# A change to a kernel

A Trainium2 kernel in Tile. Each change is traced through the code before it is run; then its result is given, and at the end why.

## The inputs

From the reference program:

~~~python
D_MODEL = 1024
BATCH = 1
SEQ = 256
DEPTH = 2
N_MIXERS = 2
N_HEADS = 16
HEAD_DIM = D_MODEL // N_HEADS
MOBA_BLOCK = 256
MOBA_TOPK = 3
Q_CHUNK = 32
ROPE_THETA = 10000.0
CONV_WIDTH = 3
D_FF = 2816
RMS_EPS = 1e-6
NEG_INF = -1e30
N_CONV_LAYERS = (DEPTH + 1) // 2
N_ATTN_LAYERS = DEPTH // 2
kernel_name = "hybrid_shortconv_moba_convffn"
_drawn_inputs = setup_inputs
def setup_inputs(seed: int = 0) -> dict:
    key = jax.random.key(seed)
    ks = jax.random.split(key, 16)
    D = D_MODEL
    f32 = jnp.float32
    def nrm(k, shape, scale):
        return jax.random.normal(k, shape, dtype=f32) * scale
    return {
        "x": nrm(ks[0], (BATCH, SEQ, D), 1.0),
        "mix_norm": 1.0 + nrm(ks[1], (DEPTH, D), 0.02),
        "sc_w_in": nrm(ks[2], (N_CONV_LAYERS, D, 3 * D), D ** -0.5),
        "sc_w_conv": nrm(ks[3], (N_CONV_LAYERS, CONV_WIDTH, D), CONV_WIDTH ** -0.5),
        "sc_w_out": nrm(ks[4], (N_CONV_LAYERS, D, D), D ** -0.5),
        "moba_w_qkv": nrm(ks[5], (N_ATTN_LAYERS, D, 3 * D), D ** -0.5),
        "moba_w_o": nrm(ks[6], (N_ATTN_LAYERS, D, D), D ** -0.5),
        "ffn_norm": 1.0 + nrm(ks[7], (DEPTH, D), 0.02),
        "ffn_w_up": nrm(ks[8], (DEPTH, D, 2 * D_FF), D ** -0.5),
        "ffn_w_conv": nrm(ks[9], (DEPTH, CONV_WIDTH, 2 * D_FF), CONV_WIDTH ** -0.5),
        "ffn_w_down": nrm(ks[10], (DEPTH, D_FF, D), D_FF ** -0.5),
        "final_norm": 1.0 + nrm(ks[11], (D,), 0.02),
    }
def setup_inputs(seed=0):
    import zlib
    import numpy as np
    out = dict(_drawn_inputs(seed))
    spreads = {}
    factors = {'ffn_norm': 3.469, 'final_norm': 2.827}
    for name, (base, spread) in spreads.items():
        noise = np.random.default_rng([zlib.crc32(name.encode()), seed]).standard_normal(out[name].shape)
        drawn = base * np.exp(spread * noise) if base else spread * noise
        out[name] = __import__('jax').numpy.asarray(drawn.astype(out[name].dtype))
    for name, factor in factors.items():
        out[name] = (out[name] * factor).astype(out[name].dtype)
    return out
~~~

## The kernel

This version passes the check below. Lines that stand in the diff are not repeated here, as marked.

~~~python
from contextlib import ExitStack
import numpy as np
import concourse.bass as bass
import concourse.tile as tile
from concourse import mybir
from concourse._compat import with_exitstack
F32 = mybir.dt.float32
F32R = mybir.dt.float32r
AF = mybir.ActivationFunctionType
ALU = mybir.AluOpType
P = 128
D = 1024
T = 256
DFF = 2816
NH = 16
HD = 64
ND = D // P
NF = DFF // P
# ... lines 19 to 34 stand in the diff
    for layer in range(2):
        if layer == 1:
            plan += [("v", h, c) for h in range(2) for c in range(4)]
            for p in range(ND):
                plan += [("q", p), ("k", p)]
            plan += [("o", p) for p in range(ND)]
        for j in range(NF):
            plan += [("up", layer, 0, j), ("up", layer, 1, j)]
            if j >= LAG_FFN:
                plan.append(("down", layer, j - LAG_FFN))
        plan += [("down", layer, j) for j in range(NF - LAG_FFN, NF)]
    return plan
# ... lines 47 to 130 stand in the diff
            S.activation(xh, xslice(m), AF.Copy, scale=gain(i, m))
            V.scalar_tensor_tensor(
# ... lines 133 to 150 stand in the diff
            E.matmul(ps[:, 0, :], ones, nm.acc[:, h, :], start=h == 0, stop=h == 1)
        if cols:
            for t in range(2):
                for h in range(2):
                    E.matmul(
                        ps[:, 1, t : t + 1],
                        nm.acc[:, h, t * P : (t + 1) * P],
                        ones[:, 0:1],
                        start=False,
                        stop=h == 1,
                        skip_group_check=True,
                    )
        n = T + 2 if cols else T
        rms = ap_.tile([P, T + 2], F32, name=f"rms{i}", tag="rms", bufs=1)
        ss = ps.rearrange("p a t -> p (a t)")[:, :n]
        mean = ap_.tile([P, T + 2], F32, name=f"mean{i}", tag="mean", bufs=1)
        V.tensor_scalar(mean[:, :n], ss, 1.0 / D, EPS, op0=ALU.mult, op1=ALU.add)
        S.activation(rms[:, :n], mean[:, :n], AF.Sqrt)
        nm.r = ap_.tile([P, T + 2], F32, name=f"rstd{i}", tag="rstd", bufs=2)
        V.reciprocal(nm.r[:, :n], rms[:, :n])
# ... lines 171 to 199 stand in the diff
        def add(self, key, a, first, last, ms=range(ND)):
            wh, wl = unit(key)
            for m in ms:
                s = slice(m * P, (m + 1) * P)
                passes(
                    self.b[m // 2][:, m % 2, :],
                    (wh[:, s], wl[:, s]),
                    a,
# ... lines 208 to 293 stand in the diff
            wh, wl = unit(("v", half, c))
            for k2 in range(2):
                k = 2 * c + k2
                s = slice(k2 * 512, (k2 + 1) * 512)
                for t in range(2):
                    ts_ = slice(t * P, (t + 1) * P)
                    dst = vps[t].rearrange("p a t -> p (a t)")
                    kw = {"skip_group_check": True}
# ... lines 302 to 417 stand in the diff
            )
        (nc.sync if pair % 2 else nc.scalar).dma_start(out[:, 2 * pair : 2 * pair + 2, :], o)
def shape_constants():
    half = HD // 2
    inv = np.float32(10000.0) ** (-np.arange(half, dtype=np.float32) / np.float32(half))
    ang = np.arange(T, dtype=np.float32)[:, None] * inv.astype(np.float32)[None, :]
    cos, sin = np.cos(ang).T, np.sin(ang).T
    c4 = np.concatenate([cos] * 4, 0)
    s4 = np.concatenate([-sin, -sin, sin, sin], 0)
    scale = np.float32(HD**-0.5)
    ropes = np.stack([c4 * scale, s4 * scale, c4, s4], 1).astype(np.float32)
    masks = np.zeros((P, P + T + 2), np.float32)
    masks[:, :P] = np.eye(P)
    row, col = np.arange(P)[:, None], np.arange(P)[None, :]
    masks[:, 2 * P : 3 * P] = np.where(col <= row, 0.0, NEG)
    for h in range(2):
        masks[:, P + T + h] = (np.arange(P) // 32) % 2 == h
    return ropes, masks
def kernel(**inputs):
    import concourse.bacc as bacc
    from concourse.bass_utils import run_bass_kernel_spmd
    a = {k: np.asarray(v) for k, v in inputs.items()}
    def columns(w, c):
        return w[:, c].reshape(ND, P, len(c)).transpose(1, 0, 2)
    def head_columns(base, p):
        h = base + 2 * p * HD + np.arange(2 * HD).reshape(2, 2, HD // 2)
# ... lines 444 to 449 stand in the diff
            return a["sc_w_out"][0][key[2] * P : (key[2] + 1) * P]
        if kind == "up":
            return columns(a["ffn_w_up"][key[1]], key[2] * DFF + key[3] * P + np.arange(P))
        if kind == "down":
            return a["ffn_w_down"][key[1]][key[2] * P : (key[2] + 1) * P]
        if kind == "v":
            w = a["moba_w_qkv"][0][:, 2 * D + key[1] * 512 : 2 * D + (key[1] + 1) * 512]
            return w.reshape(ND, P, 512)[2 * key[2] : 2 * key[2] + 2].transpose(1, 0, 2)
# ... lines 458 to 481 stand in the diff
    }
    arrays = {k: np.ascontiguousarray(v) for k, v in arrays.items()}
    nc = bacc.Bacc("TRN2", target_bir_lowering=False, num_devices=1)
    args = [
        nc.dram_tensor(n, v.shape, mybir.dt.from_np(v.dtype), kind="ExternalInput").ap()
        for n, v in arrays.items()
    ]
    args.append(nc.dram_tensor("out", (P, ND, T), F32, kind="ExternalOutput").ap())
    with tile.TileContext(nc) as tc:
        trunk(tc, *args)
    r = run_bass_kernel_spmd(nc, [arrays], core_ids=[0])
    got = np.asarray(r.results[0]["out"])
    return np.ascontiguousarray(got.transpose(2, 1, 0).reshape(1, T, D))
~~~

## The check

Each version is built for the chip and then run in the instruction-level simulator with its race detector on. The run must end, and the outputs must be finite and agree with the reference within bounds. A version can fail by a data race, a semaphore race, a deadlock, NaN or inf, wrong values, a read of memory that it has not written, or a refusal by the build. The simulator fills memory that was never written with NaN and refuses most reads of bytes that still belong to an earlier tile. Tile gives a tile its slot at its first write; tiles of one tag take their slots in the order in which the code first writes them, while other ready work may be reordered; a deadlock over slots is found when the kernel is built.

## Change 1, to the kernel above

~~~diff
--- before.py
+++ after.py
@@ -19,16 +19,21 @@
 EPS = 1e-6
 NEG = -1e30
 U = 1024
+U0 = 3 * 2 * P
 LAG_MIX = 2
-LAG_FFN = 3
-CHUNK = 2
+LAG_FFN = 4
 NG = 5
+LOADS = 5
+SPLITS = 5
+AHEAD = 3
 NBIG = 10
-NT = 8
+NT = 10
+NPS = 7
 def weight_plan():
-    plan = []
+    plan = [("first", q) for q in range(4)]
     for j in range(ND):
-        plan += [("in", 0, 1, j), ("in", 0, 2, j), ("in", 0, 0, j)]
+        if j:
+            plan += [("in", 0, 1, j), ("in", 0, 2, j), ("in", 0, 0, j)]
         if j >= LAG_MIX:
             plan.append(("out", 0, j - LAG_MIX))
     plan += [("out", 0, j) for j in range(ND - LAG_MIX, ND)]
@@ -47,84 +52,109 @@
 PLAN = weight_plan()
 INDEX = {k: i for i, k in enumerate(PLAN)}
 NU = len(PLAN)
-CHUNKS = [(0, 1), (1, 1), (2, 1), (3, 1)]
-while CHUNKS[-1][0] + CHUNKS[-1][1] < NU:
-    _s = CHUNKS[-1][0] + CHUNKS[-1][1]
-    CHUNKS.append((_s, min(CHUNK, NU - _s)))
-CHUNK_OF = {}
-for _c, (_s, _n) in enumerate(CHUNKS):
-    for _i in range(_n):
-        CHUNK_OF[_s + _i] = (_c, _i)
+WIDTH = [U0 if k[0] == "first" else U for k in PLAN]
+CHUNKS = [[0], [1], [2], [3], [4]]
+while CHUNKS[-1][-1] + 1 < NU:
+    _s = CHUNKS[-1][-1] + 1
+    CHUNKS.append(list(range(_s, min(_s + 2, NU))))
+CHUNK_OF = {u: (c, sum(WIDTH[v] for v in us if v < u)) for c, us in enumerate(CHUNKS) for u in us}
+CHUNK_WIDTH = [sum(WIDTH[u] for u in us) for us in CHUNKS]
+CHUNK_START = [P * sum(CHUNK_WIDTH[:c]) for c in range(len(CHUNKS))]
+class InOrder:
+    def __init__(self, tc, engine):
+        self.tc, self.engine, self.last = tc, engine, None
+    def __getattr__(self, name):
+        f = getattr(self.engine, name)
+        def call(*args, **kw):
+            r = f(*args, **kw)
+            if self.last is not None:
+                self.tc.add_manual_dep(
+                    r.ins,
+                    self.last.name,
+                    mybir.DependencyInfo(
+                        mybir.DependencyClass.NoSync, mybir.DependencyReason.DATA
+                    ),
+                    reason="issue order",
+                )
+            self.last = r.ins
+            return r
+        return call
 @with_exitstack
-def trunk(ctx: ExitStack, tc: tile.TileContext, x, wall, small, ropes, masks, out):
+def trunk(ctx: ExitStack, tc: tile.TileContext, x, wall, gains, small, ropes, masks, out):
     nc = tc.nc
-    V, S, G, E = nc.vector, nc.scalar, nc.gpsimd, nc.tensor
+    V, S, G, E = (InOrder(tc, e) for e in (nc.vector, nc.scalar, nc.gpsimd, nc.tensor))
     cp = ctx.enter_context(tc.tile_pool(name="cp", bufs=1))
-    wp = ctx.enter_context(tc.tile_pool(name="wp", bufs=3))
+    wp = ctx.enter_context(tc.tile_pool(name="wp", bufs=LOADS))
     ap_ = ctx.enter_context(tc.tile_pool(name="act", bufs=2))
     pp = ctx.enter_context(tc.tile_pool(name="pp", bufs=4, space=bass.MemoryType.PSUM))
     xt = [cp.tile([P, 2, T], F32, name=f"xt{i}") for i in range(4)]
-    sm = cp.tile([P, NG * ND + 3 * ND + 2 * 3 * 2 * NF], F32, name="sm")
+    gn_c = cp.tile([P, NG * ND], F32, name="gn_c")
+    sm = cp.tile([P, 3 * ND + 2 * 3 * 2 * NF], F32, name="sm")
     rope_c = cp.tile([P, 4, T], F32, name="rope_c")
     mk = cp.tile([P, P + T + 2], F32, name="mk")
     ones = cp.tile([P, P], F32, name="ones")
     def gain(i, m):
-        return sm[:, i * ND + m : i * ND + m + 1]
+        return gn_c[:, i * ND + m : i * ND + m + 1]
     def mix_tap(t, j):
-        o = NG * ND + t * ND + j
+        o = t * ND + j
         return sm[:, o : o + 1]
     def ffn_tap(layer, t, half, j):
-        o = NG * ND + 3 * ND + ((layer * 3 + t) * 2 + half) * NF + j
+        o = 3 * ND + ((layer * 3 + t) * 2 + half) * NF + j
         return sm[:, o : o + 1]
     state = {"dma": 0, "split": 0}
     raw, hi, lo = {}, {}, {}
-    def load_chunk(c):
-        s, n = CHUNKS[c]
-        raw[c] = wp.tile([P, n * U], F32, name=f"raw{c}", tag="raw", bufs=5)
-        nc.sync.dma_start(
-            raw[c], wall[s * P * U : (s + n) * P * U].rearrange("(p f) -> p f", p=P)
-        )
-    def split_chunk(c):
-        n = CHUNKS[c][1]
-        hi[c] = wp.tile([P, n * U], F32R, name=f"hi{c}", tag="hi")
-        lo[c] = wp.tile([P, n * U], F32R, name=f"lo{c}", tag="lo")
-        S.activation(hi[c], raw[c], AF.Copy)
-        V.tensor_sub(lo[c], raw[c], hi[c].bitcast(F32))
-    def ahead(u, loads, splits):
-        c = CHUNK_OF[min(u, NU - 1)][0]
-        while state["dma"] < min(len(CHUNKS), c + loads + 1):
-            load_chunk(state["dma"])
-            state["dma"] += 1
-        while state["split"] < min(len(CHUNKS), c + splits + 1):
-            split_chunk(state["split"])
-            state["split"] += 1
+    def load_chunk():
+        c = state["dma"]
+        state["dma"] += 1
+        w = CHUNK_WIDTH[c]
+        raw[c] = wp.tile([P, w], F32, name=f"raw{c}", tag="raw", bufs=LOADS)
+        s = CHUNK_START[c]
+        nc.sync.dma_start(raw[c], wall[s : s + P * w].rearrange("(p f) -> p f", p=P))
+    def split_next():
+        u = state["split"]
+        if u >= NU:
+            return
+        state["split"] += 1
+        c, o = CHUNK_OF[u]
+        while state["dma"] <= min(c + LOADS - 1, len(CHUNKS) - 1):
+            load_chunk()
+        w = WIDTH[u]
+        src = raw[c][:, o : o + w]
+        hi[u] = wp.tile([P, w], F32R, name=f"hi{u}", tag="hi", bufs=SPLITS)
+        lo[u] = wp.tile([P, w], F32R, name=f"lo{u}", tag="lo", bufs=SPLITS)
+        S.activation(hi[u], src, AF.Copy)
+        V.tensor_sub(lo[u], src, hi[u].bitcast(F32))
     def unit(key):
         u = INDEX[key]
-        ahead(u, 4, 1)
-        c, i = CHUNK_OF[u]
-        return hi[c][:, i * U : (i + 1) * U], lo[c][:, i * U : (i + 1) * U]
-    state["dma"] = 1
-    nc.scalar.dma_start(sm, small)
-    for i in range(4):
-        nc.scalar.dma_start(xt[i], x[:, 2 * i : 2 * i + 2, :])
-        if i == 0:
-            load_chunk(0)
-    nc.gpsimd.dma_start(rope_c, ropes)
-    nc.gpsimd.dma_start(mk, masks)
-    ident = mk[:, 0:P]
-    causal1 = mk[:, P : P + T]
-    causal0 = causal1[:, P:T]
-    hmask = [mk[:, P + T + h : P + T + h + 1] for h in range(2)]
-    V.memset(ones, 1.0)
+        while state["split"] <= u:
+            split_next()
+        return hi[u], lo[u]
+    tasks = []
+    def spawn(*gens):
+        tasks.extend(gens)
+    def slot(splits=1):
+        for _ in range(splits):
+            split_next()
+        for g in list(tasks):
+            if next(g, StopIteration) is StopIteration:
+                tasks.remove(g)
     def bank(name, tag="b"):
         return pp.tile([P, 2, T], F32, name=name, tag=tag, bufs=4)
     class Norm:
-        pass
+        def __init__(self):
+            self.xh, self.xl, self.acc = [None] * ND, [None] * ND, None
     def xslice(m):
         return xt[m // 2][:, m % 2, :]
-    def prep(i, pair, nm):
-        if not hasattr(nm, "xh"):
-            nm.xh, nm.xl, nm.acc = [None] * ND, [None] * ND, None
+    def square(i, pair, nm):
+        sq = ap_.tile([P, 2, T], F32, name=f"sq{i}_{pair}", tag="big", bufs=NBIG)
+        S.activation(sq, xt[pair], AF.Square)
+        if pair == 0:
+            nm.acc = sq
+        else:
+            acc = ap_.tile([P, 2, T], F32, name=f"acc{i}_{pair}", tag="big", bufs=NBIG)
+            G.tensor_add(acc, nm.acc, sq)
+            nm.acc = acc
+    def scaled(i, pair, nm):
         for m in (2 * pair, 2 * pair + 1):
             xh = ap_.tile([P, T], F32R, name=f"xh{i}_{m}", tag=f"xh{m}", bufs=1)
             xl = ap_.tile([P, T], F32R, name=f"xl{i}_{m}", tag=f"xl{m}", bufs=1)
@@ -133,18 +163,12 @@
                 xl, xslice(m), gain(i, m), xh.bitcast(F32), op0=ALU.mult, op1=ALU.subtract
             )
             nm.xh[m], nm.xl[m] = xh, xl
+    def prep(i, pair, nm):
+        scaled(i, pair, nm)
         square(i, pair, nm)
-    def square(i, pair, nm):
-        if pair == 0:
-            nm.acc = None
-        sq = ap_.tile([P, 2, T], F32, name=f"sq{i}_{pair}", tag="big", bufs=NBIG)
-        S.activation(sq, xt[pair], AF.Square)
-        if pair == 0:
-            nm.acc = sq
-        else:
-            acc = ap_.tile([P, 2, T], F32, name=f"acc{i}_{pair}", tag="big", bufs=NBIG)
-            G.tensor_add(acc, nm.acc, sq)
-            nm.acc = acc
+    def sqrt_table():
+        t = ap_.tile([P, 1], F32, name="warm", tag="warm", bufs=1)
+        S.activation(t, ones[:, 0:1], AF.Sqrt)
     def finish_norm(i, nm, squared=False, cols=False):
         ps = bank(f"ss{i}")
         for h in range(2):
@@ -171,29 +195,20 @@
         if squared:
             nm.r2 = ap_.tile([P, T], F32, name=f"rstd2{i}", tag="rstd2", bufs=1)
             V.tensor_mul(nm.r2, nm.r[:, :T], nm.r[:, :T])
-    def passes(dst, w, a, start, stop, last=True):
+    def passes(dst, w, a, start, stop):
         wh, wl = w
         ah, al = a
         kw = {"skip_group_check": True}
         E.matmul(dst, wh, ah, start=start, stop=False, **kw)
         E.matmul(dst, wh, al, start=False, stop=False, **kw)
         E.matmul(dst, wl, ah, start=False, stop=stop, **kw)
-    def project(dsts, keys, nm, together=1):
-        ws = [unit(k) for k in keys]
-        cuts = [(0, 6), (6, 8)] if together > 1 else [(0, 8)]
-        for n, group in enumerate([range(len(dsts))] if together > 1 else [[d] for d in range(len(dsts))]):
-            for a, b in cuts:
-                for d in group:
-                    wh, wl = ws[d]
-                    for k in range(a, b):
-                        s = slice(k * P, (k + 1) * P)
-                        passes(
-                            dsts[d],
-                            (wh[:, s], wl[:, s]),
-                            (nm.xh[k], nm.xl[k]),
-                            start=k == 0 and d == 0,
-                            stop=k == 7,
-                        )
+    def project(dst, w, nm, ks=range(ND), start=True):
+        wh, wl = w
+        for k in ks:
+            s = slice(k * P, (k + 1) * P)
+            passes(
+                dst, (wh[:, s], wl[:, s]), (nm.xh[k], nm.xl[k]), start=start and k == 0, stop=k == ND - 1
+            )
     class Accum:
         def __init__(self, name):
             self.b = [bank(f"{name}{i}", tag="a") for i in range(4)]
@@ -208,86 +223,180 @@
                     start=first and m % 2 == 0,
                     stop=last,
                 )
-    def residual(acc, pair):
-        V.tensor_add(xt[pair], xt[pair], acc.b[pair])
+        def finish(self, keys, parts, then):
+            for pair in range(4):
+                for m in (2 * pair, 2 * pair + 1):
+                    for n, (key, a) in enumerate(zip(keys, parts)):
+                        self.add(key, a, False, n == len(keys) - 1, [m])
+                V.tensor_add(xt[pair], xt[pair], self.b[pair])
+                then(pair)
+                if pair % 2:
+                    slot()
+    def split_act(h, l, v):
+        S.activation(h, v, AF.Copy)
+        V.tensor_sub(l, v, h.bitcast(F32))
+    def half_tile(name):
+        return ap_.tile([P, T], F32, name=name, tag="t", bufs=NT)
+    def pair_tile(name):
+        return ap_.tile([P, 2, T], F32, name=name, tag="big", bufs=NBIG)
+    def split_tiles(name):
+        return tuple(
+            ap_.tile([P, T], F32R, name=name + c, tag="ps" + c, bufs=NPS) for c in "hl"
+        )
     def taps(y, src, w):
         S.activation(y, src, AF.Copy, scale=w(2))
         V.scalar_tensor_tensor(y[:, 1:], src[:, : T - 1], w(1), y[:, 1:], op0=ALU.mult, op1=ALU.add)
         V.scalar_tensor_tensor(y[:, 2:], src[:, : T - 2], w(0), y[:, 2:], op0=ALU.mult, op1=ALU.add)
-    def split_act(v, name, tag, bufs):
-        h = ap_.tile([P, T], F32R, name=name + "h", tag=tag + "h", bufs=bufs)
-        l = ap_.tile([P, T], F32R, name=name + "l", tag=tag + "l", bufs=bufs)
-        S.activation(h, v, AF.Copy)
-        V.tensor_sub(l, v, h.bitcast(F32))
-        return h, l
+    nc.scalar.dma_start(gn_c, gains)
+    for i in range(4):
+        nc.scalar.dma_start(xt[i], x[:, 2 * i : 2 * i + 2, :])
+        load_chunk()
+    nc.gpsimd.dma_start(sm, small)
+    nc.gpsimd.dma_start(rope_c, ropes)
+    nc.gpsimd.dma_start(mk, masks)
+    ident = mk[:, 0:P]
+    causal1 = mk[:, P : P + T]
+    causal0 = causal1[:, P:T]
+    hmask = [mk[:, P + T + h : P + T + h + 1] for h in range(2)]
+    V.memset(ones, 1.0)
+    sqrt_table()
     nm = Norm()
-    for pair in range(4):
-        prep(0, pair, nm)
     acc, ys = Accum("mo"), {}
-    for j in range(ND):
-        cv_ps = bank(f"cv{j}")
-        b_ps = bank(f"b{j}")
-        project([cv_ps[:, 0, :], cv_ps[:, 1, :]], [("in", 0, 1, j), ("in", 0, 2, j)], nm)
-        project([b_ps[:, 0, :]], [("in", 0, 0, j)], nm)
-        if j == 0:
-            finish_norm(0, nm, squared=True)
-        cn = ap_.tile([P, T], F32, name=f"cn{j}", tag="t", bufs=NT)
-        cv = ap_.tile([P, T], F32, name=f"cvs{j}", tag="t", bufs=NT)
-        y = ap_.tile([P, T], F32, name=f"y{j}", tag="t", bufs=NT)
-        V.tensor_mul(cn, cv_ps[:, 0, :], nm.r2)
+    def mix_cv(j, cv_ps, out_y):
+        cn, cv, y = (half_tile(f"{n}{j}") for n in ("cn", "cv", "y"))
+        V.tensor_mul(cn, cv_ps[:, 0, :], nm0.r2)
+        yield
         V.tensor_mul(cv, cv_ps[:, 1, :], cn)
+        yield
         taps(y, cv, lambda t: mix_tap(t, j))
-        G.tensor_mul(y, y, nm.r[:, :T])
-        yb = ap_.tile([P, T], F32, name=f"yb{j}", tag="t", bufs=NT)
-        V.tensor_mul(yb, b_ps[:, 0, :], y)
-        ys[j] = split_act(yb, f"ys{j}", "ps", LAG_FFN + 2)
+        G.tensor_mul(y, y, nm0.r[:, :T])
+        out_y.append(y)
+    def mix_b(j, b_ps, in_y):
+        yield
+        yb = half_tile(f"yb{j}")
+        V.tensor_mul(yb, b_ps[:, 0, :], in_y[0])
+        yield
+        ys[j] = split_tiles(f"ys{j}")
+        split_act(*ys[j], yb)
+    nm0 = nm
+    cv_ps, b_ps = bank("cv0"), bank("b0")
+    dsts = (cv_ps[:, 0, :], cv_ps[:, 1, :], b_ps[:, 0, :])
+    for q in range(4):
+        scaled(0, q, nm)
+        wh, wl = unit(("first", q))
+        for k2 in range(2):
+            for i, dst in enumerate(dsts):
+                s = slice((2 * i + k2) * P, (2 * i + k2 + 1) * P)
+                k = 2 * q + k2
+                passes(
+                    dst, (wh[:, s], wl[:, s]), (nm.xh[k], nm.xl[k]), start=k == 0 and i != 1, stop=k == 7
+                )
+    for q in range(4):
+        split_next()
+        square(0, q, nm)
+    finish_norm(0, nm, squared=True)
+    box = []
+    spawn(mix_cv(0, cv_ps, box))
+    slot()
+    spawn(mix_b(0, b_ps, box))
+    for j in range(1, ND):
+        cv_ps, b_ps, box = bank(f"cv{j}"), bank(f"b{j}"), []
+        project(cv_ps[:, 0, :], unit(("in", 0, 1, j)), nm)
+        spawn(mix_cv(j, cv_ps, box))
+        slot()
+        project(cv_ps[:, 1, :], unit(("in", 0, 2, j)), nm, start=False)
+        slot()
+        project(b_ps[:, 0, :], unit(("in", 0, 0, j)), nm)
+        spawn(mix_b(j, b_ps, box))
+        slot()
         if j >= LAG_MIX:
             acc.add(("out", 0, j - LAG_MIX), ys[j - LAG_MIX], j == LAG_MIX, False)
+            slot()
+    while tasks:
+        slot(0)
     nm = Norm()
-    for pair in range(4):
-        for m in (2 * pair, 2 * pair + 1):
-            for j in range(ND - LAG_MIX, ND):
-                acc.add(("out", 0, j), ys[j], False, j == ND - 1, [m])
-        residual(acc, pair)
-        prep(1, pair, nm)
+    acc.finish(
+        [("out", 0, j) for j in (ND - 2, ND - 1)],
+        [ys[j] for j in (ND - 2, ND - 1)],
+        lambda pair: prep(1, pair, nm),
+    )
     def ffn(layer, nm, i, then):
         acc, ps = Accum(f"fo{layer}"), {}
+        gus = {}
+        def half(j, h, gn, y):
+            V.tensor_mul(gn[:, h, :], gus[j][:, h, :], nm.r[:, :T])
+            yield
+            taps(y[:, h, :], gn[:, h, :], lambda t: ffn_tap(layer, t, h, j))
+        def whole(j):
+            gn, y = pair_tile(f"gn{layer}_{j}"), pair_tile(f"gy{layer}_{j}")
+            s, p = half_tile(f"s{layer}_{j}"), half_tile(f"p{layer}_{j}")
+            a = half(j, 0, gn, y)
+            next(a)
+            yield
+            next(a, None)
+            b = half(j, 1, gn, y)
+            next(b)
+            yield
+            S.activation(s, y[:, 0, :], AF.Silu)
+            next(b, None)
+            yield
+            V.tensor_mul(p, s, y[:, 1, :])
+            yield
+            ps[j] = split_tiles(f"ps{layer}_{j}")
+            split_act(*ps[j], p)
         for j in range(NF):
-            gu = bank(f"gu{layer}_{j}")
-            project(
-                [gu[:, 0, :], gu[:, 1, :]],
-                [("up", layer, 0, j), ("up", layer, 1, j)],
-                nm,
-                together=2 if j == 0 else 1,
-            )
+            gu = gus[j] = bank(f"gu{layer}_{j}")
+            wg, wu = unit(("up", layer, 0, j)), unit(("up", layer, 1, j))
             if j == 0:
+                for ks in ((0, 1), (2, 3), (4, 5), (6, 7)):
+                    project(gu[:, 0, :], wg, nm, ks)
+                    project(gu[:, 1, :], wu, nm, ks, start=False)
+                slot()
                 finish_norm(i, nm)
-            gn = ap_.tile([P, 2, T], F32, name=f"gn{layer}_{j}", tag="big", bufs=NBIG)
-            y = ap_.tile([P, 2, T], F32, name=f"gy{layer}_{j}", tag="big", bufs=NBIG)
-            V.tensor_mul(gn, gu, nm.r[:, None, :T].to_broadcast([P, 2, T]))
-            taps(y[:, 0, :], gn[:, 0, :], lambda t: ffn_tap(layer, t, 0, j))
-            taps(y[:, 1, :], gn[:, 1, :], lambda t: ffn_tap(layer, t, 1, j))
-            s = ap_.tile([P, T], F32, name=f"s{layer}_{j}", tag="t", bufs=NT)
-            S.activation(s, y[:, 0, :], AF.Silu)
-            p = ap_.tile([P, T], F32, name=f"p{layer}_{j}", tag="t", bufs=NT)
-            V.tensor_mul(p, s, y[:, 1, :])
-            ps[j] = split_act(p, f"ps{layer}_{j}", "ps", LAG_FFN + 2)
+                spawn(whole(j))
+                slot()
+            else:
+                project(gu[:, 0, :], wg, nm)
+                spawn(whole(j))
+                slot()
+                project(gu[:, 1, :], wu, nm, start=False)
+                slot()
             if j >= LAG_FFN:
                 acc.add(("down", layer, j - LAG_FFN), ps[j - LAG_FFN], j == LAG_FFN, False)
+                slot()
         for j in range(NF - LAG_FFN, NF - 2):
             acc.add(("down", layer, j), ps[j], False, False)
-        for pair in range(4):
-            for m in (2 * pair, 2 * pair + 1):
-                for j in (NF - 2, NF - 1):
-                    acc.add(("down", layer, j), ps[j], False, j == NF - 1, [m])
-            residual(acc, pair)
-            then(pair)
+            slot()
+        while tasks:
+            slot(0)
+        sqrt_table()
+        acc.finish(
+            [("down", layer, j) for j in (NF - 2, NF - 1)],
+            [ps[j] for j in (NF - 2, NF - 1)],
+            then,
+        )
     nm2 = Norm()
     ffn(0, nm, 1, lambda pair: prep(2, pair, nm2))
     nm = nm2
     vz = [cp.tile([P, NH, P], F32, name=f"vz{t}") for t in range(2)]
+    rope = cp.tile([P, 4, T], F32, name="rope")
     for t in range(2):
         G.memset(vz[t], 0.0)
+    def evac_v(half, vps):
+        for t in range(2):
+            src = vps[t].rearrange("p a t -> p (a t)").rearrange("p (h d) -> p h d", d=HD)
+            for e in range(2):
+                S.activation(
+                    vz[t][:, half * 8 + e : half * 8 + 8 : 2, e * HD : (e + 1) * HD],
+                    src[:, e::2, :],
+                    AF.Copy,
+                    scale=nm.r[:, T + t : T + t + 1],
+                )
+            yield
+    def scale_rope():
+        for i in range(4):
+            G.tensor_mul(rope[:, i, :], rope_c[:, i, :], nm.r[:, :T])
+            yield
     for half in range(2):
         vps = [bank(f"v{half}_{t}") for t in range(2)]
         for c in range(4):
@@ -302,116 +411,133 @@
                     E.matmul(dst, nm.xh[k][:, ts_], wh[:, s], start=k == 0, stop=False, **kw)
                     E.matmul(dst, nm.xl[k][:, ts_], wh[:, s], start=False, stop=False, **kw)
                     E.matmul(dst, nm.xh[k][:, ts_], wl[:, s], start=False, stop=k == 7, **kw)
-        if half == 0:
-            finish_norm(2, nm, cols=True)
-            rope = cp.tile([P, 4, T], F32, name="rope")
-            for i in range(4):
-                V.tensor_mul(rope[:, i, :], rope_c[:, i, :], nm.r[:, :T])
-        for t in range(2):
-            src = vps[t].rearrange("p a t -> p (a t)").rearrange("p (h d) -> p h d", d=HD)
-            for e in range(2):
-                S.activation(
-                    vz[t][:, half * 8 + e : half * 8 + 8 : 2, e * HD : (e + 1) * HD],
-                    src[:, e::2, :],
-                    AF.Copy,
-                    scale=nm.r[:, T + t : T + t + 1],
-                )
+            if half == 0 and c == 3:
+                finish_norm(2, nm, cols=True)
+                spawn(scale_rope())
+            if c == 3:
+                spawn(evac_v(half, vps))
+            slot()
     def rotate(dst, ps, ci, tag):
-        rot = ap_.tile([P, T], F32, name=f"rot{tag}", tag="t", bufs=NT)
+        rot, t1 = half_tile(f"rot{tag}"), half_tile(f"t1{tag}")
         S.activation(rot[0:64, :], ps[64:128, :], AF.Copy)
         S.activation(rot[64:128, :], ps[0:64, :], AF.Copy)
-        t1 = ap_.tile([P, T], F32, name=f"t1{tag}", tag="t", bufs=NT)
         V.tensor_mul(t1, ps, rope[:, ci, :])
         G.tensor_mul(rot, rot, rope[:, ci + 1, :])
+        yield
         V.tensor_add(dst, t1, rot)
-    os_ = [None] * ND
-    def qk(p):
-        ps = bank(f"qk{p}")
-        project([ps[:, 0, :], ps[:, 1, :]], [("q", p), ("k", p)], nm)
-        q = ap_.tile([P, T], F32, name=f"q{p}", tag="t", bufs=NT)
-        k = ap_.tile([P, T], F32, name=f"k{p}", tag="t", bufs=NT)
-        rotate(q, ps[:, 0, :], 0, f"q{p}")
-        rotate(k, ps[:, 1, :], 2, f"k{p}")
-        kz = ap_.tile([P, 2, T], F32, name=f"kz{p}", tag="big", bufs=NBIG)
+    os_, qs, kzs, prs = {}, {}, {}, {}
+    def q_task(p, ps):
+        qs[p] = half_tile(f"q{p}")
+        yield from rotate(qs[p], ps[:, 0, :], 0, f"q{p}")
+    def k_task(p, ps):
+        k = half_tile(f"k{p}")
+        yield from rotate(k, ps[:, 1, :], 2, f"k{p}")
+        kz = kzs[p] = pair_tile(f"kz{p}")
         for h in range(2):
             S.activation(kz[:, h, :], k, AF.Copy, scale=hmask[h])
-        return q, kz
-    def scores(p, q, kz):
+    def scores(p):
+        q, kz = qs.pop(p), kzs.pop(p)
         s0 = bank(f"s0_{p}", tag="a")
         s1 = bank(f"s1_{p}", tag="a")
         E.matmul(s0[:, :, :P], q[:, 0:P], kz[:, :, :P], start=True, stop=True)
         E.matmul(s1, q[:, P:T], kz, start=True, stop=True)
-        mx = ap_.tile([P, 4], F32, name=f"mx{p}", tag="mx")
-        sm0 = ap_.tile([P, 2, T], F32, name=f"sm0_{p}", tag="big", bufs=NBIG)
-        sm1 = ap_.tile([P, 2, T], F32, name=f"sm1_{p}", tag="big", bufs=NBIG)
-        for h in range(2):
-            for t, (src, dst, msk, n) in enumerate(((s0, sm0, causal0, P), (s1, sm1, causal1, T))):
-                V.tensor_tensor_reduce(
-                    dst[:, h, :n], src[:, h, :n], msk, op0=ALU.add, op1=ALU.max, scale=1.0,
-                    scalar=-3.0e38, accum_out=mx[:, 2 * h + t : 2 * h + t + 1],
-                )
-        nmx = ap_.tile([P, 4], F32, name=f"nmx{p}", tag="nmx")
+        spawn(softmax(p, s0, s1))
+    def softmax(p, s0, s1):
+        sm0, sm1 = pair_tile(f"sm0_{p}"), pair_tile(f"sm1_{p}")
+        mx, nmx, sums, inv = (
+            ap_.tile([P, 4], F32, name=f"{n}{p}", tag=n) for n in ("mx", "nmx", "sums", "inv")
+        )
+        parts = [
+            (2 * h + t, src[:, h, :n], dst[:, h, :n], msk)
+            for h in range(2)
+            for t, (src, dst, msk, n) in enumerate(((s0, sm0, causal0, P), (s1, sm1, causal1, T)))
+        ]
+        for c, src, dst, msk in parts:
+            V.tensor_tensor_reduce(
+                dst, src, msk, op0=ALU.add, op1=ALU.max, scale=1.0, scalar=-3.0e38,
+                accum_out=mx[:, c : c + 1],
+            )
         V.tensor_scalar(nmx, mx, -1.0, None, op0=ALU.mult)
-        sums = ap_.tile([P, 4], F32, name=f"sums{p}", tag="sums")
-        for h in range(2):
-            for t, (dst, n) in enumerate(((sm0, P), (sm1, T))):
-                c = 2 * h + t
-                S.activation(
-                    dst[:, h, :n], dst[:, h, :n], AF.Exp, bias=nmx[:, c : c + 1],
-                    accum_out=sums[:, c : c + 1],
-                )
-        inv = ap_.tile([P, 4], F32, name=f"inv{p}", tag="inv")
+        yield
+        for c, _, dst, _ in parts:
+            S.activation(dst, dst, AF.Exp, bias=nmx[:, c : c + 1], accum_out=sums[:, c : c + 1])
+        yield
         V.reciprocal(inv, sums)
-        for h in range(2):
-            for t, (dst, n) in enumerate(((sm0, P), (sm1, T))):
-                c = 2 * h + t
-                V.tensor_scalar(dst[:, h, :n], dst[:, h, :n], inv[:, c : c + 1], None, op0=ALU.mult)
-        return sm0, sm1
-    def attend(p, sm0, sm1):
+        for c, _, dst, _ in parts:
+            V.tensor_scalar(dst, dst, inv[:, c : c + 1], None, op0=ALU.mult)
+        prs[p] = (sm0, sm1)
+    def attend(p):
+        sm0, sm1 = prs.pop(p)
         pts = []
         for h in range(2):
             pt = bank(f"pt{p}_{h}", tag="a").rearrange("p a t -> p (a t)")
             E.transpose(pt[:, 0:P], sm0[:, h, 0:P], ident)
             E.transpose(pt[:, P:T], sm1[:, h, 0:P], ident)
             E.transpose(pt[:, T : T + P], sm1[:, h, P:T], ident)
-            pt_sb = ap_.tile([P, 2, T], F32, name=f"ptsb{p}_{h}", tag="big", bufs=NBIG).rearrange("p a t -> p (a t)")[:, : T + P]
+            sb = pair_tile(f"ptsb{p}_{h}").rearrange("p a t -> p (a t)")[:, : T + P]
             if h == 0:
-                S.activation(pt_sb, pt[:, : T + P], AF.Copy)
+                S.activation(sb, pt[:, : T + P], AF.Copy)
             else:
-                V.tensor_copy(pt_sb, pt[:, : T + P])
-            pts.append(pt_sb)
+                V.tensor_copy(sb, pt[:, : T + P])
+            pts.append(sb)
+        return pts
+    def values(p, pts):
         o = bank(f"o{p}")
+        kw = {"skip_group_check": True}
         for h in range(2):
-            E.matmul(o[:, 0, :], vz[0][:, 2 * p + h, :], pts[h][:, 0:T], start=h == 0, stop=False, skip_group_check=True)
-            E.matmul(o[:, 0, P:T], vz[1][:, 2 * p + h, :], pts[h][:, T : T + P], start=False, stop=h == 1, skip_group_check=True)
-        oh = ap_.tile([P, T], F32R, name=f"oh{p}", tag=f"oh{p}", bufs=1)
-        ol = ap_.tile([P, T], F32R, name=f"ol{p}", tag=f"ol{p}", bufs=1)
-        S.activation(oh, o[:, 0, :], AF.Copy)
-        V.tensor_sub(ol, o[:, 0, :], oh.bitcast(F32))
-        os_[p] = (oh, ol)
-    qks, prs = {}, {}
-    for p in range(ND + 2):
-        if p < ND:
-            qks[p] = qk(p)
-        if 0 <= p - 1 < ND:
-            prs[p - 1] = scores(p - 1, *qks.pop(p - 1))
-        if 0 <= p - 2 < ND:
-            attend(p - 2, *prs.pop(p - 2))
-    acc = Accum("ao")
+            v0, v1 = vz[0][:, 2 * p + h, :], vz[1][:, 2 * p + h, :]
+            E.matmul(o[:, 0, :], v0, pts[h][:, 0:T], start=h == 0, stop=False, **kw)
+            E.matmul(o[:, 0, P:T], v1, pts[h][:, T : T + P], start=False, stop=h == 1, **kw)
+        os_[p] = tuple(
+            ap_.tile([P, T], F32R, name=f"o{c}{p}", tag=f"o{c}{p}", bufs=1) for c in "hl"
+        )
+        split_act(*os_[p], o[:, 0, :])
+    pts = {}
+    def ready(queue):
+        return [min(queue)] if queue else []
+    for p in range(ND):
+        ps = bank(f"qk{p}")
+        project(ps[:, 0, :], unit(("q", p)), nm)
+        spawn(q_task(p, ps))
+        slot()
+        for i in ready(kzs):
+            scores(i)
+        for i in ready(pts):
+            values(i, pts.pop(i))
+        project(ps[:, 1, :], unit(("k", p)), nm, start=False)
+        spawn(k_task(p, ps))
+        slot()
+        for i in ready(prs):
+            pts[i] = attend(i)
+    slot()
+    for i in ready(kzs):
+        scores(i)
+    acc = None
     for p in range(ND - 2):
+        for i in ready(pts):
+            values(i, pts.pop(i))
+        for i in ready(prs):
+            pts[i] = attend(i)
+        acc = acc or Accum("ao")
         acc.add(("o", p), os_[p], p == 0, False)
+        slot()
+    while len(os_) < ND:
+        slot(0)
+        for i in ready(prs):
+            pts[i] = attend(i)
+        for i in ready(pts):
+            values(i, pts.pop(i))
     nm = Norm()
-    for pair in range(4):
-        for m in (2 * pair, 2 * pair + 1):
-            for p in (ND - 2, ND - 1):
-                acc.add(("o", p), os_[p], False, p == ND - 1, [m])
-        residual(acc, pair)
-        prep(3, pair, nm)
+    acc.finish(
+        [("o", p) for p in (ND - 2, ND - 1)],
+        [os_[p] for p in (ND - 2, ND - 1)],
+        lambda pair: prep(3, pair, nm),
+    )
     nmf = Norm()
     ffn(1, nm, 3, lambda pair: square(4, pair, nmf))
     finish_norm(4, nmf)
     for pair in range(4):
-        o = ap_.tile([P, 2, T], F32, name=f"of{pair}", tag="big", bufs=NBIG)
+        o = pair_tile(f"of{pair}")
         for m in (2 * pair, 2 * pair + 1):
             V.scalar_tensor_tensor(
                 o[:, m % 2, :], xslice(m), gain(4, m), nmf.r[:, :T], op0=ALU.mult, op1=ALU.mult
@@ -444,6 +570,9 @@
         return h.transpose(1, 0, 2).reshape(-1)
     def weight(key):
         kind = key[0]
+        if kind == "first":
+            w = a["sc_w_in"][0].reshape(4, 2, P, 3, ND, P)[key[1], :, :, :, 0, :]
+            return w[:, :, [1, 2, 0]].transpose(1, 2, 0, 3)
         if kind == "in":
             return columns(a["sc_w_in"][0], key[2] * D + key[3] * P + np.arange(P))
         if kind == "out":
@@ -458,24 +587,21 @@
         if kind in "qk":
             return columns(a["moba_w_qkv"][0], head_columns(D * "qk".index(kind), key[1]))
         return a["moba_w_o"][0][key[1] * P : (key[1] + 1) * P]
-    units = [np.ascontiguousarray(weight(k)).reshape(P, U) for k in PLAN]
+    units = [np.ascontiguousarray(weight(k)).reshape(P, -1) for k in PLAN]
     wall = np.concatenate(
-        [np.concatenate(units[s : s + n], 1).reshape(-1) for s, n in CHUNKS]
+        [np.concatenate([units[u] for u in us], 1).reshape(-1) for us in CHUNKS]
     )
-    g = np.stack(
+    gains = np.stack(
         [a["mix_norm"][0], a["ffn_norm"][0], a["mix_norm"][1], a["ffn_norm"][1], a["final_norm"]]
     )
     small = np.concatenate(
-        [
-            g.reshape(NG * ND, P),
-            a["sc_w_conv"][0].reshape(3 * ND, P),
-            a["ffn_w_conv"].reshape(2 * 3 * 2 * NF, P),
-        ]
+        [a["sc_w_conv"][0].reshape(3 * ND, P), a["ffn_w_conv"].reshape(2 * 3 * 2 * NF, P)]
     ).T
     ropes, masks = shape_constants()
     arrays = {
         "x": a["x"][0].T.reshape(ND, P, T).transpose(1, 0, 2),
         "wall": wall,
+        "gains": gains.reshape(NG * ND, P).T,
         "small": small,
         "ropes": ropes,
         "masks": masks,
~~~

### Trace

1. Hunks in order.
 - Constants: `LAG_FFN` 3→4, `LOADS`, `SPLITS` = 5, `NT` 10, `NPS` 7; the plan gains four "first" units of width `U0` = 768.
 - `CHUNKS` become lists of units with offsets; `InOrder` chains each engine's instructions by manual edges.
 - `trunk` gains `gains`; `gn_c` and `sm` are separated. Splits go per unit (tags "hi", "lo", 5 slots each); `raw` has 5.
 - `slot()` makes one split, then advances generator tasks. Norm, square and scaled are rearranged; `project` takes `ks` and `start`.
 - `finish` closes accumulators by pair. Mixer, FFN, v, q/k and softmax become tasks.
 - Host: "first" weights, `units`, `gains`, `small`.

2. Host layout. For "first", the reshape to (4,2,P,3,ND,P) with key[1] and j = 0 leaves (k2, p, part, col). After `[1,2,0]` and `transpose(1,2,0,3)` it is (p, part, k2, col), 6·128 = 768 wide. The device slices `(2*i+k2)*P`, with i = 0 and 1 for cv and 2 for b. These agree. `CHUNK_START` multiplies the summed widths by P, and `wall` joins units along the columns per chunk, so the offsets agree. `gain` drops no offset, and `mix_tap` and `ffn_tap` both lose `NG*ND` as `small` does.

3. Space. `raw` is 5·8 KiB as before; hi and lo go from 3·8·2 = 48 KiB to 5·4·2 = 40 KiB. `ps` grows by 4 KiB and `t` by 2 KiB, so the total falls.

4. First bank. Does `start=k == 0 and i != 1` leave `cv_ps[:, 1, :]` uncleared? The i = 0 matmul with start precedes it on the same bank. The Trainium skill's PSUM page says such a start clears the written bits over the whole 2 KiB bank, and matmuls complete in program order, so i = 1 overwrites at k = 0. `b_ps` starts itself. The FFN's second half with `start=False` works the same way. Closed.

5. Split ring. How far ahead do splits run? "first" uses units 0–3 and brings the split count to 4; four `split_next()` calls give 8; the single `slot()` gives 9. The next unit is 4, so five are live, exactly `SPLITS`. At j = 1, unit 4 is projected, then a slot splits unit 9 over unit 4's slot, whose readers are already issued. From j = 2 there are four units and four slots. The lead stays five.

6. `finish`. The slot after pair 1 splits over the slot of the first of its two units, still to be read in pairs 2 and 3. Does this lock? That split waits on E; the pair 2 and 3 matmuls read weights, parts and accumulator banks that are already made, and E precedes them only with E work. S and V wait and then proceed. In the mixer and the FFN, tasks are drained by `while tasks: slot(0)` first. No cycle; two units, two slots.

7. FFN: j = 0 has two units and two slots; j > 0 has two and two, plus one `add` with one slot once j ≥ 4; the tail's j = 18, 19 have one each; finish two and two. v: eight units, eight slots. q/k: two and two. The lead at the end of the q/k loop is five: o0..o4 live.

8. After that loop comes a bare `slot()` with no unit used. `split_next` creates `hi` for o5 while o0..o4 hold all five slots and `acc.add(("o", 0), ...)` has not been written yet. Who waits for whom? `S.activation(hi[u], src, AF.Copy)` for o5 waits for o0's release, thus for E's matmuls in `add(o0)`. In that same slot, after the split, `k_task(7)` resumes from its yield and issues `S.activation(kz[:, h, :], k, ...)`. `InOrder` puts that after the o5 split on S. Next `scores(7)` issues `E.matmul(s1, q[:, P:T], kz, ...)`, which reads that kz, and `add(o0)` comes later on E under the same chaining. So: S split o5 → E add(o0) → E scores(7) → S kz(7) → S split o5. A closed ring.

9. Could kz(7) have been issued earlier? `rotate` yields once, after the `G.tensor_mul`. The loop's last slot takes `k_task(7)` to that yield only, so the rest falls in the bare slot. Could the split be skipped? `if u >= NU: return` does not apply: the layer 1 FFN units still follow in `PLAN`. Could the scheduler move kz ahead of the split? The manual edge from `self.last` forbids it. The ring stands.

10. PSUM tag "a" has four banks. `acc = acc or Accum("ao")` takes its banks at p = 0, where `add` writes all m and hence all four. `softmax(7)` is spawned by `scores(7)` after the bare slot. The slot at p = 0 runs the maxima, p = 1 the Exp, p = 2 the normalisation that sets `prs[7]`. At p = 3 `attend(7)` asks for `bank(f"pt{p}_{h}", tag="a")`. The four banks belong to "ao" until `V.tensor_add(xt[pair], xt[pair], self.b[pair])` in `finish`, which follows later adds on E. E's transpose for head pair 7 waits for an "ao" bank, and that bank waits for E matmuls chained behind the transpose. This is a second ring, independent of the first. `scores` needs no more banks by then.

11. Remaining places. `evac_v(0)` and `scale_rope` read `nm.r`, written by `finish_norm(2, ...)` just before. `rotate` reads `rope`; the first read of slices 0 and 1 is in the first q slot. `scale_rope` starts at half 0's c = 3 slot and finishes index 3 three slots later, during half 1, before any q task. `mk` and `rope_c` are loaded by DMAs issued beforehand. G touches only SBUF operands. No other fault is visible.

12. Weighing: values and addresses hold up; the faults are two slot cycles in the transition from attention to its output projection. Both follow from program order fixed by `InOrder`, so no schedule avoids them, and a slot deadlock is found while the kernel is built. The forecast is a deadlock, with the o5 split met first and the "a" banks behind it.

Verdict before the run: it deadlocks (chance of passing: 4 in 100).

### Result

The version deadlocked.

~~~text
DeadlockException: Deadlock detected!
Tile raw71_4822 (needed by I-4823, InstDMACopy from kernel.py::112) is waiting for a slot of tag 'raw' of pool 'wp' (bufs=5); all of that tag's slots are held by raw66_4235, raw67_4358, raw68_4481, raw69_4604, raw70_4727.
Tile hi128_4769 (needed by I-4771, InstActivation from kernel.py::69) is waiting for a slot of tag 'hi' of pool 'wp' (bufs=5); all of that tag's slots are held by hi123_4483, hi124_4548, hi125_4606, hi126_4671, hi127_4729.
If the tiles on a line above must be live at the same time, raise bufs= for their tag or give some of them another tag.
  line 616, in kernel: with tile.TileContext(nc) as tc:
~~~

## Trying a fix

Step 8: hi128 is o5's split, hi123 to hi127 are o0 to o4; raw71 waits for raw66, which holds o4 and o5. Step 10's second ring stands too, already at `attend(6)`. A repair must finish attention, without splits, before `Accum("ao")` is written.

~~~diff
--- before.py
+++ after.py
@@ -510,16 +510,7 @@
         for i in ready(prs):
             pts[i] = attend(i)
-    slot()
+    slot(0)
     for i in ready(kzs):
         scores(i)
-    acc = None
-    for p in range(ND - 2):
-        for i in ready(pts):
-            values(i, pts.pop(i))
-        for i in ready(prs):
-            pts[i] = attend(i)
-        acc = acc or Accum("ao")
-        acc.add(("o", p), os_[p], p == 0, False)
-        slot()
     while len(os_) < ND:
         slot(0)
@@ -528,4 +519,8 @@
         for i in ready(pts):
             values(i, pts.pop(i))
+    acc = Accum("ao")
+    for p in range(ND - 2):
+        acc.add(("o", p), os_[p], p == 0, False)
+        slot()
     nm = Norm()
     acc.finish(
~~~

`slot(0)` makes no split, so kz7 and the last softmax steps no longer wait for o0. Three drain rounds end with `values(7)`, using at most nine of the ten "big" slots; only then does "ao" take the four "a" banks. The o5 split then follows `add` of o0. Six loop slots and two in `finish` leave the five-unit lead for layer 1. The remaining risk is a value or race fault that the deadlock hid. Chance of passing: 87 in 100.

The patched version passed the check.

The run confirms that the patched order passes the check, though not on a chip. `slot(0)` and the drain were not tested apart. The patch removes the rings but adds more order than needed, and gives up the overlap of the last head pairs with the output projection. "A repair must finish attention" is too strong: with `slot(0)` kept, giving the last score and transpose banks another tag would also part them from "ao". That tag would have to be "b", since "a" and "b" take all eight PSUM banks.

## Why change 1 failed

The deciding rule, from the code and the message: a slot is held until its tile's last use is done, so no first write may need a slot whose release depends on that write, for example through data or, under forced issue order, because it is queued behind it. Before the change, splits ran one chunk ahead in three slots without `InOrder`, and attention was written out before `Accum("ao")`. The second fault is the same rule for PSUM: "ao" takes all four "a" banks and frees none before `finish`.

On a chip. The build stops while the instructions are being ordered, so no program exists and nothing reaches a chip.

The trace in hindsight. Steps 8 and 9 decided it, and the message confirms o5 waiting on o0 to o4.

Step 12, "the faults are two slot cycles", undercounts, and step 11's "No other fault is visible" is false with it: there are at least four. Two of the "ao" banks need those of `s0_7` and `s1_7`, freed by softmax(7)'s maxima. These follow the next split on V, which waits for an output-projection add, while add(o0) needs those banks. Step 10 asks only who waits for "ao", not what "ao" waits for. The surplus split also puts every later split one use too early: o6's, in the p = 0 slot, waits for add(o1), while softmax(6)'s normalisation, behind that split on V, feeds attend(6), which E issues before add(o1). Steps 8 and 9 stop at o5; `slot(0)` alone would remove this ring too.

Step 10's own ring is met sooner than it shows: `prs[6]` is set in the p = 0 slot, so attend(6) asks at p = 1, before attend(7) at p = 3. Step 12 is also wrong that this ring follows from `InOrder`: `finish` reads `os_[6]` and `os_[7]`, whose values need those transposes, so the "ao" banks could not be freed first even without the manual edges. Neither "a" ring was run separately; the patched version has neither, since it makes no split while attention drains and writes "ao" only after `values(7)`.

To carry over. When splits run a fixed lead ahead in a full ring and issue order is forced, look for any slot call without a matching use, and ask whether the use that frees the slot depends on work queued behind that split. At a phase change, also ask who must free the PSUM banks the new accumulator takes, and who still needs banks while it holds them.
